# A change to a kernel

A Trainium2 kernel in Tile for eight cores. Each change is traced through the code before it is run; then its result is given, and at the end why.

## The inputs

From the reference program:

~~~python
D_MODEL = 1024
BATCH = 1
SEQ = 512
DEPTH = 1
M_HEADS = 4
M_V_WIDTH = 2 * D_MODEL
M_QK_WIDTH = D_MODEL
M_DV = M_V_WIDTH // M_HEADS
M_DK = M_QK_WIDTH // M_HEADS
M_CHUNK = 128
CONV_K = 4
A_HEADS = D_MODEL // 128
A_DH = 64
A_QK_WIDTH = A_HEADS * 2 * A_DH
A_V_WIDTH = A_HEADS * 2 * A_DH
Q_BLOCK = 128
REL_BUCKETS = 32
REL_MAX_DIST = 128
EPS = 1e-6
SPLITS = (M_QK_WIDTH, M_QK_WIDTH, M_V_WIDTH, M_V_WIDTH, M_V_WIDTH, M_HEADS, M_HEADS,
          A_QK_WIDTH, A_QK_WIDTH, A_V_WIDTH, A_V_WIDTH, D_MODEL, D_MODEL)
N_IN = 3 * M_QK_WIDTH - M_QK_WIDTH + 3 * M_V_WIDTH + 2 * M_HEADS + 2 * A_QK_WIDTH + 2 * A_V_WIDTH + 2 * D_MODEL
kernel_name = "hybrid_mlstm_diffattn_gated_block"
_drawn_inputs = setup_float32
def setup_float32(seed: int = 0) -> dict:
    key = jax.random.key(0)
    ks = jax.random.split(key, 24)
    nrm = jax.random.normal
    f32 = jnp.float32
    x = nrm(ks[0], (BATCH, SEQ, D_MODEL), f32)
    c = nrm(ks[1], (BATCH, D_MODEL), f32)
    norm_g = 1.0 + 0.05 * nrm(ks[2], (DEPTH, D_MODEL), f32)
    w_ada = 0.5 * D_MODEL ** -0.5 * nrm(ks[3], (DEPTH, D_MODEL, 3 * D_MODEL), f32)
    b_ada = 0.02 * nrm(ks[4], (DEPTH, 3 * D_MODEL), f32)
    w_in = D_MODEL ** -0.5 * nrm(ks[5], (DEPTH, D_MODEL, N_IN), f32)
    b_i = 0.1 * nrm(ks[6], (DEPTH, M_HEADS), f32)
    b_f = jnp.linspace(3.0, 6.0, M_HEADS, dtype=f32)[None] + 0.1 * nrm(ks[7], (DEPTH, M_HEADS), f32)
    b_if = jnp.concatenate([b_i, b_f], axis=-1)
    conv_w = CONV_K ** -0.5 * nrm(ks[8], (DEPTH, CONV_K, 2 * M_QK_WIDTH), f32)
    conv_b = 0.02 * nrm(ks[9], (DEPTH, 2 * M_QK_WIDTH), f32)
    mnorm_g = 1.0 + 0.05 * nrm(ks[10], (DEPTH, M_V_WIDTH), f32)
    w_proj_m = M_V_WIDTH ** -0.5 * nrm(ks[11], (DEPTH, M_V_WIDTH, D_MODEL), f32)
    lam_q1 = 0.1 * nrm(ks[12], (DEPTH, A_DH), f32)
    lam_k1 = 0.1 * nrm(ks[13], (DEPTH, A_DH), f32)
    lam_q2 = 0.1 * nrm(ks[14], (DEPTH, A_DH), f32)
    lam_k2 = 0.1 * nrm(ks[15], (DEPTH, A_DH), f32)
    anorm_g = 1.0 + 0.05 * nrm(ks[16], (DEPTH, A_V_WIDTH), f32)
    w_proj_a = A_V_WIDTH ** -0.5 * nrm(ks[17], (DEPTH, A_V_WIDTH, D_MODEL), f32)
    w_out = D_MODEL ** -0.5 * nrm(ks[18], (DEPTH, D_MODEL, D_MODEL), f32)
    rel_bias = 0.5 * nrm(ks[19], (REL_BUCKETS, A_HEADS), f32)
    final_g = 1.0 + 0.05 * nrm(ks[20], (D_MODEL,), f32)
    return {"x": x, "c": c, "norm_g": norm_g, "w_ada": w_ada, "b_ada": b_ada, "w_in": w_in,
            "b_if": b_if, "conv_w": conv_w, "conv_b": conv_b, "mnorm_g": mnorm_g, "w_proj_m": w_proj_m,
            "lam_q1": lam_q1, "lam_k1": lam_k1, "lam_q2": lam_q2, "lam_k2": lam_k2, "anorm_g": anorm_g,
            "w_proj_a": w_proj_a, "w_out": w_out, "rel_bias": rel_bias, "final_g": final_g}
def setup_float32(seed=0):
    import zlib
    import numpy as np
    out = dict(_drawn_inputs(seed))
    spreads = {}
    factors = {'norm_g': 5.159,
     'b_ada': 4.244,
     'conv_b': 186.133,
     'mnorm_g': 8.0,
     'lam_q1': 8.0,
     'lam_k1': 5.171,
     'lam_q2': 64.0,
     'lam_k2': 8.0,
     'anorm_g': 8.0,
     'rel_bias': 3.319}
    for name, (base, spread) in spreads.items():
        noise = np.random.default_rng([zlib.crc32(name.encode()), seed]).standard_normal(out[name].shape)
        drawn = base * np.exp(spread * noise) if base else spread * noise
        out[name] = __import__('jax').numpy.asarray(drawn.astype(out[name].dtype))
    for name, factor in factors.items():
        out[name] = (out[name] * factor).astype(out[name].dtype)
    return out
def setup_inputs():
    return {k: jnp.asarray(v).astype(jnp.bfloat16) for k, v in setup_float32(0).items()}
~~~

## The kernel

This version passes the check below.

~~~python
import math
import numpy as np
import concourse.bass as bass
from concourse import mybir
from concourse.kernels.custom_comms.operand import DstId, remote_transfer
from concourse.libnrt import PhysicalAddress, get_dma_mask_from_physical, logical_to_physical_core_id
BF = mybir.dt.bfloat16
F32 = mybir.dt.float32
I32 = mybir.dt.int32
ALU = mybir.AluOpType
ACT = mybir.ActivationFunctionType
AX = mybir.AxisListType
GROUPS = [list(range(8))]
EPS = 1e-6
BIG = 1e30
ALL8 = ("core_a", "core_b", "hbm")
def input_shard_spec():
    return {
        "w_ada": (None, None, ALL8),
        "b_ada": (None, ALL8),
        "mnorm_g": (None, ALL8),
        "anorm_g": (None, ALL8),
        "rel_bias": (None, ALL8),
    }
def _route(arm, rank):
    dst = arm.logical - arm.logical % 8 + rank
    phys = logical_to_physical_core_id(dst, arm.pa.node_id, trn_type="TRN2")
    return PhysicalAddress.from_phys(phys, arm.pa.node_id)
def _t5_bucket(n):
    max_exact = 16
    nf = np.maximum(n, 1).astype(np.float32)
    large = max_exact + (
        np.log(nf / np.float32(max_exact)) / np.float32(math.log(128 / max_exact)) * np.float32(16)
    ).astype(np.int32)
    large = np.minimum(large, 31)
    return np.where(n < max_exact, n, large)
def _const_pack():
    import ml_dtypes
    r = np.arange(128)
    ident = (r[:, None] == r[None, :]).astype(np.float32)
    anti = (r[:, None] == 127 - r[None, :]).astype(np.float32)
    tri = (r[:, None] <= r[None, :]).astype(np.float32)
    sel = ((r[:, None] % 32) == (r[None, :] % 32)).astype(np.float32) / 1024.0
    mask = np.where(r[:, None] > r[None, :], BIG, 0.0).astype(np.float32)
    pack = np.concatenate([ident, sel, anti, tri, mask], axis=1).astype(ml_dtypes.bfloat16)
    m = np.arange(640)
    rel = 511 - m
    oh = np.zeros((33, 640), np.float32)
    buck = _t5_bucket(np.maximum(rel, 0))
    for i in range(640):
        if rel[i] >= 0:
            oh[buck[i], i] = 1.0
        else:
            oh[32, i] = 1.0
    return pack, oh.astype(ml_dtypes.bfloat16)
def kernel(tc, ins, outs):
    nc = tc.nc
    pack_np, oh_np = _const_pack()
    pack_d = nc.inline_tensor(pack_np, name="cpack")
    oh_d = nc.inline_tensor(oh_np, name="onehot")
    pid = nc.sync.partition_id()
    hd = pid // 2
    pidv = nc.vector.partition_id()
    hdv = pidv // 2
    qoff = 256 * hd + 1024 * (pid % 2)
    chv = 2 * hdv + 8 * (pidv % 2)
    from contextlib import ExitStack
    with ExitStack() as st:
        P = st.enter_context(tc.tile_pool(name="sb", bufs=1))
        R2 = st.enter_context(tc.tile_pool(name="rot", bufs=2))
        PS = st.enter_context(tc.tile_pool(name="ps", bufs=1, space=bass.MemoryType.PSUM))
        ET = mybir.EngineType
        region = ExitStack()
        region.enter_context(tc.manual_schedule(engines={ET.PE, ET.Activation, ET.DVE, ET.SP}))
        DR = st.enter_context(tc.tile_pool(name="dr", bufs=1, space=bass.MemoryType.DRAM))
        def sb(shape, dt, name, tag=None):
            return P.tile(shape, dt, name=name, **({"tag": tag} if tag else {}))
        def pa(name):
            return PS.tile([128, 512], F32, name=name, tag="a", bufs=4)
        def pb(name):
            return PS.tile([128, 512], F32, name=name, tag="b", bufs=4)
        def bfv(t, b):
            return t[:].bitcast(BF).rearrange("p (b c) -> p b c", b=b)
        V, S, G, T = nc.vector, nc.scalar, nc.gpsimd, nc.tensor
        cp = sb([128, 640], BF, "cp")
        S.dma_start(out=cp[:, 0:256], in_=pack_d[:, 0:256])
        ident = cp[:, 0:128]
        anti = cp[:, 256:384]
        maskb = cp[:, 512:640]
        prm = sb([32, 128], BF, "prm")
        S.dma_start(out=prm[0:8, :], in_=ins["c"][0].rearrange("(r p) -> r p", p=128))
        ohs = sb([33, 640], BF, "ohs")
        tabc = sb([33, 1], BF, "tabc")
        V.memset(tabc[:], -BIG)
        xo = sb([64, 1024], BF, "xo")
        nc.sync.dma_start(out=xo[:], in_=ins["x"][0][bass.ds(64 * pid, 64), :])
        ada = sb([128, 8, 384], BF, "ada", "r6")
        adv = ins["w_ada"][0].rearrange("(k p) n -> p k n", p=128)
        S.dma_start(out=ada[:, 0:2, :], in_=adv[:, 0:2, :])
        S.dma_start(out=ada[:, 2:8, :], in_=adv[:, 2:8, :])
        nc.sync.dma_start(out=prm[8:16, :], in_=ins["norm_g"][0].rearrange("(r p) -> r p", p=128))
        nc.sync.dma_start(out=prm[16:19, :], in_=ins["b_ada"][0].rearrange("(r p) -> r p", p=128))
        xt = sb([128, 4, 1024], BF, "xt", "r8")
        xv = ins["x"][0].rearrange("(i p) n -> p i n", p=128)
        for i in range(4):
            nc.sync.dma_start(out=xt[:, i, :], in_=xv[:, i, :])
        ogs = [sb([128, 8, 256], BF, f"og{s}") for s in range(2)]
        for s in range(2):
            G.memset(ogs[s][0 : (64, 96)[s]], 0.0)
        warm = sb([128, 512], BF, "warm")
        V.memset(warm[:], 0.0)
        wt = sb([128, 1], F32, "wt")
        V.memset(wt[:], 0.0)
        S.activation(wt[:], wt[:], ACT.Exp)
        onesf = sb([128, 128], F32, "onesf")
        V.memset(onesf[:], 1.0)
        vext = sb([128, 4, 257], BF, "vext")
        V.memset(vext[:, :, 256:257], 1.0)
        raws = [sb([128, 515], BF, f"raw{f}") for f in range(2)]
        for f in range(2):
            V.memset(raws[f][:, 0:3], 0.0)
        zero4 = sb([128, 4], F32, "zero4")
        V.memset(zero4[:], 0.0)
        epsc = sb([128, 1], F32, "epsc")
        V.memset(epsc[:], EPS)
        lfp = sb([128, 4], F32, "lfp")
        V.memset(lfp[:, 0:1], 0.0)
        scr = sb([1, 16], F32, "scr")
        V.memset(scr[:, bass.ds(chv, 2)], 0.0)
        idf = sb([128, 128], F32, "idf")
        V.tensor_copy(idf[:], ident)
        self_ = sb([128, 128], F32, "self")
        V.tensor_copy(self_[:], cp[:, 128:256])
        def dummies(n, name):
            t = pb("warm" + name)
            for i in range(n):
                T.matmul(t[:], lhsT=warm[:, 0:128], rhs=warm[:], start=True, stop=True)
        def rsqrt(out, x, n, name, p=128, fill=()):
            fill = list(fill)
            def gap():
                if fill:
                    fill.pop(0)()
            y = R2.tile([p, n], F32, name="rq_y" + name, tag="rqy" + name)
            t = R2.tile([p, n], F32, name="rq_t" + name, tag="rqt" + name)
            xh = R2.tile([p, n], F32, name="rq_x" + name, tag="rqx" + name)
            V.tensor_scalar(y[:].bitcast(I32), x.bitcast(I32), -0.5, 1597463007.0, ALU.mult, ALU.add)
            V.tensor_scalar_mul(xh[:], x, -0.5)
            for it in range(2):
                if n == 1:
                    V.tensor_scalar(t[:], y[:], y[:], xh[:], ALU.mult, ALU.mult)
                else:
                    V.tensor_mul(t[:], y[:], y[:])
                    gap()
                    V.tensor_mul(t[:], t[:], xh[:])
                gap()
                V.scalar_tensor_tensor(out if it == 1 else y[:], t[:], 1.5, y[:], ALU.add, ALU.mult)
                if it == 0:
                    gap()
            while fill:
                gap()
        def gather(out_ap, in_ap, stream, pattern, rearr=False):
            with tc.collective(replica_groups=GROUPS, shared_outs=[out_ap], sems=1, stream=stream) as cc:
                (recv,) = cc.sems
                kw = {"rearrange": pattern} if rearr else {"repeat": pattern}
                inc = cc.remote_dma_broadcast_einops(out_ap, in_ap, remote_sem=recv, **kw)
                cc.wait_inc(recv, inc, acquire=[out_ap])
        dummies(7, "0")
        p = pb("prmt")
        T.transpose(bfv(p, 1)[:, 0, 0:8], prm[0:8, :], ident[0:8, 0:8])
        cc0 = sb([128, 8], F32, "cc0")
        V.tensor_copy(cc0[:], bfv(p, 1)[:, 0, 0:8])
        ch = sb([128, 8], F32, "ch")
        V.tensor_scalar_mul(ch[:], cc0[:], 0.5)
        th = sb([128, 8], F32, "cth")
        S.activation(th[:], cc0[:], ACT.Tanh, scale=0.5)
        xss = sb([64, 2], F32, "xss")
        j0 = R2.tile([64, 512], BF, name="jx0", tag="junk")
        S.activation(j0[:], xo[:, 0:512], ACT.Square, scale=1.0 / 32, accum_out=xss[:, 0:1])
        j1 = R2.tile([64, 512], BF, name="jx1", tag="junkv")
        V.scalar_tensor_tensor(
            j1[:], xo[:, 512:1024], 1.0 / 1024, xo[:, 512:1024], ALU.mult, ALU.mult, accum_out=xss[:, 1:2]
        )
        cact = sb([128, 8], F32, "cact")
        V.scalar_tensor_tensor(cact[:], th[:], 1.0, ch[:], ALU.add, ALU.mult)
        chl = sb([128, 8, 2], BF, "chl")
        V.tensor_copy(chl[:, :, 0], cact[:])
        xr = sb([64, 1], F32, "xr")
        V.tensor_scalar(xr[:], xss[:, 0:1], xss[:, 1:2], EPS, ALU.add, ALU.add)
        V.tensor_sub(chl[:, :, 1], cact[:], chl[:, :, 0])
        dummies(2, "a")
        mpk = sb([128, 67], F32, "mpk")
        rsqrt(xr[:], xr[:], 1, "x", p=64)
        p = pb("modp")
        for q in range(4):
            for j in range(3):
                c0 = 8 * j + 2 * q
                for k in range(2 * q, 2 * q + 2):
                    T.matmul(
                        p[:, c0 : c0 + 2],
                        lhsT=ada[:, k, 128 * j : 128 * j + 128],
                        rhs=chl[:, k, :],
                        start=k == 2 * q,
                        stop=k == 2 * q + 1,
                    )
            if q < 3:
                dummies(1, f"m{q}")
        pp = pb("prmt2")
        T.transpose(bfv(pp, 1)[:, 0, 0:19], prm[0:19, :], ident[0:19, 0:19])
        pc = sb([128, 19], F32, "pc")
        V.tensor_copy(pc[:], bfv(pp, 1)[:, 0, 0:19])
        msum = sb([128, 3], F32, "msum")
        V.reduce_sum(msum[:], p[:, 0:24].rearrange("p (j q) -> p j q", j=3), axis=AX.X)
        V.tensor_add(mpk[:, 64:67], msum[:], pc[:, 16:19])
        rrp = pb("rrp")
        T.matmul(rrp[:, 0:64], lhsT=xr[:].to_broadcast([64, 128]), rhs=idf[0:64, 0:64], start=True, stop=True)
        V.tensor_copy(mpk[:, 0:64], rrp[:, 0:64])
        modg = sb([128, 8, 67], F32, "modg")
        gather(modg[:], mpk[:], "mod", "R p f -> S p R f")
        rrep = modg[:, :, 0:64]
        wA = sb([128, 8, 1024], BF, "wA", "r16b")
        w_qk, w_qa, w_ka, w_vg = wA[:, :, 0:256], wA[:, :, 256:384], wA[:, :, 384:512], wA[:, :, 512:904]
        V.tensor_copy(w_vg[0:1, 0, 0:1], mpk[0:1, 64:65])
        xT = [pa(f"xT{i}") for i in range(4)]
        for i in range(4):
            for k in range(8):
                T.transpose(
                    bfv(xT[k // 2], 2)[:, k % 2, 128 * i : 128 * i + 128],
                    xt[:, i, 128 * k : 128 * k + 128],
                    ident,
                )
        dummies(3, "1")
        win = ins["w_in"][0].rearrange("(k p) n -> p k n", p=128)
        def wload(tile_ap, off, width, k0=0, k1=8):
            nc.sync.dma_start(out=tile_ap, in_=win[:, k0:k1, bass.ds(off, width)])
        wload(w_vg[:, 0:4, 0:256], 2048 + 256 * pid, 256, 0, 4)
        wload(w_vg[:, 0:4, 256:384], 10248 + 128 * pid, 128, 0, 4)
        nc.sync.dma_start(out=w_vg[:, :, 384:392], in_=win[:, :, 8192:8200])
        wload(w_vg[:, 4:8, 0:256], 2048 + 256 * pid, 256, 4, 8)
        wload(w_vg[:, 4:8, 256:384], 10248 + 128 * pid, 128, 4, 8)
        bif = sb([128, 8], BF, "bif")
        prm2 = sb([83, 128], BF, "prm2")
        rrow = sb([1, 640], BF, "rrow")
        TT = sb([128, 512], BF, "TT")
        lams = sb([128, 4, 64], BF, "lams")
        def lamload(i, n):
            nc.sync.dma_start(out=lams[:, i, :], in_=ins[n][0].partition_broadcast(128))
        wload(w_qk[:, 0:4, :], qoff, 256, 0, 4)
        nc.sync.dma_start(out=bif[:], in_=ins["b_if"][0].partition_broadcast(128))
        nc.sync.dma_start(out=tabc[0:32, :], in_=ins["rel_bias"][:, :])
        wload(w_qk[:, 4:8, :], qoff, 256, 4, 8)
        nc.sync.dma_start(out=ohs[:], in_=oh_d[:, :])
        nc.sync.dma_start(out=prm2[0:64, :], in_=ins["conv_w"][0].rearrange("t (r p) -> (t r) p", p=128))
        lamload(0, "lam_q1")
        wload(w_qa, 8200 + 128 * pid, 128)
        nc.sync.dma_start(out=prm2[64:80, :], in_=ins["conv_b"][0].rearrange("(r p) -> r p", p=128))
        nc.sync.dma_start(out=prm2[80:82, :], in_=ins["mnorm_g"][0].rearrange("(r p) -> r p", p=128))
        lamload(1, "lam_k1")
        wload(w_ka, 9224 + 128 * pid, 128)
        nc.sync.dma_start(out=prm2[82:83, :], in_=ins["anorm_g"][0].rearrange("(r p) -> r p", p=128))
        lamload(2, "lam_q2")
        nc.sync.dma_start(out=cp[:, 256:640], in_=pack_d[:, 256:640])
        lamload(3, "lam_k2")
        mod = sb([128, 24], F32, "mod")
        Acol = sb([128, 8], F32, "Acol")
        xrt = sb([128, 8, 512], F32, "xrt", "r16")
        hT = sb([128, 8, 512], BF, "hT")
        def xscale(k, r0, r1):
            V.tensor_mul(
                xrt[:, k, 64 * r0 : 64 * r1].rearrange("p (r t) -> p r t", t=64),
                bfv(xT[k // 2], 2)[:, k % 2, 64 * r0 : 64 * r1].rearrange("p (r t) -> p r t", t=64),
                rrep[:, r0:r1, :],
            )
        def hact(k, sl):
            return S.activation(
                hT[:, k, sl], xrt[:, k, sl], ACT.Identity, bias=mod[:, k : k + 1], scale=Acol[:, k : k + 1]
            )
        V.tensor_copy(mod[:].rearrange("p (r j) -> p r j", r=8), modg[:, :, 64:67])
        xscale(0, 0, 4)
        V.scalar_tensor_tensor(Acol[:], mod[:, 8:16], 1.0, pc[:, 8:16], ALU.add, ALU.mult)
        hact(0, slice(0, 256))
        xscale(0, 4, 8)
        hact(0, slice(256, 512))
        gb = sb([128, 8], BF, "gb")
        for k in range(1, 8):
            xscale(k, 0, 8)
            if k == 4:
                V.tensor_scalar_mul(gb[:], mod[:, 16:24], 0.5)
            if k in (1, 4, 7):
                lastv = V.tensor_scalar(
                    hT[:, k, :], xrt[:, k, :], Acol[:, k : k + 1], mod[:, k : k + 1], ALU.mult, ALU.add
                )
            else:
                lasts = hact(k, slice(0, 512))
        def proj_feat(w, c0, name):
            ps = pa(name)
            for k in range(8):
                T.matmul(ps[:], lhsT=w[:, k, c0 : c0 + 128], rhs=hT[:, k, :], start=k == 0, stop=k == 7)
            return ps
        def proj_tok(w, n, i, name):
            ps = pa(name)
            for k in range(8):
                T.matmul(
                    ps[:, 0:n],
                    lhsT=hT[:, k, 128 * i : 128 * i + 128],
                    rhs=w[:, k, 0:n],
                    start=k == 0,
                    stop=k == 7,
                )
            return ps
        vps = [pb(f"v{i}") for i in range(4)]
        def vmm(k, part, tiles):
            sl = (slice(0, 256), slice(256, 392))[part]
            for i in tiles:
                mm = T.matmul(
                    vps[i][:, sl],
                    lhsT=hT[:, k, 128 * i : 128 * i + 128],
                    rhs=w_vg[:, k, sl],
                    start=k == 0 and part == 0,
                    stop=k == 7,
                    skip_group_check=True,
                )
            return mm
        vmm(0, 0, (0, 1))
        vmm(0, 0, (2, 3))
        vmm(1, 0, range(4))
        vmm(0, 1, range(4))
        vmm(1, 1, range(4))
        grep = sb([128, 1024], BF, "grep")
        def gate_row(h):
            p = pa(f"grp{h}")
            for j in range(4):
                T.matmul(
                    p[:, 128 * j : 128 * j + 128],
                    lhsT=gb[:, 4 * h + j : 4 * h + j + 1].to_broadcast([128, 128]),
                    rhs=ident,
                    start=True,
                    stop=True,
                )
            S.copy(grep[:, 512 * h : 512 * h + 512], p[:])
        for k in range(2, 7):
            for part in range(2):
                vmm(k, part, range(4))
            if k in (4, 5):
                gate_row(k - 4)
        for i in range(4):
            for part in range(2):
                lastm = vmm(7, part, (i,))
        vas = sb([128, 4, 128], BF, "vas")
        gts = sb([128, 4, 8], F32, "gts")
        region.close()
        region.enter_context(tc.manual_schedule(engines={ET.PE, ET.Activation, ET.DVE, ET.SP}))
        region.enter_context(tc.issue_after(lasts.ins))
        region.enter_context(tc.issue_after(lastv.ins))
        region.enter_context(tc.issue_after(lastm.ins))
        for i in range(4):
            V.tensor_add(gts[:, i, :], vps[i][:, 384:392], bif[:])
        fi = sb([128, 4], F32, "fi")
        V.tensor_copy(fi[:], gts[:, :, bass.ds(hdv + 4, 1)].rearrange("p a b -> p (a b)"))
        fa = sb([128, 4], F32, "fa")
        V.scalar_tensor_tensor(fa[:], fi[:], -1.0, fi[:], ALU.mult, ALU.min)
        ii = sb([128, 4], F32, "ii")
        V.tensor_copy(ii[:], gts[:, :, bass.ds(hdv, 1)].rearrange("p a b -> p (a b)"))
        fe = sb([128, 4], F32, "fe")
        S.activation(fe[:], fa[:], ACT.Exp)
        f1 = sb([128, 4], F32, "f1")
        f2 = sb([128, 4], F32, "f2")
        fy = sb([128, 4], F32, "fy")
        fx = sb([128, 4], F32, "fx")
        lf = sb([128, 4], F32, "lf")
        V.tensor_scalar(f1[:], fe[:], 3.0, 6.0, ALU.mult, ALU.add)
        V.scalar_tensor_tensor(f2[:], fe[:], 6.0, fe[:], ALU.add, ALU.mult)
        V.tensor_mul(f1[:], f1[:], fe[:])
        V.tensor_scalar_add(f2[:], f2[:], 6.0)
        for i in range(4):
            S.copy(vext[:, i, 0:256], vps[i][:, 0:256])
            S.copy(vas[:, i, :], vps[i][:, 256:384])
        qaT = sb([128, 512], BF, "qaT")
        kaT = sb([128, 512], BF, "kaT")
        ps = proj_feat(w_qk, 0, "qk0")
        V.tensor_copy(raws[0][:, 3:515], ps[:])
        V.reciprocal(f2[:], f2[:])
        for c0 in (0, 320):
            p = pa("rp")
            T.matmul(p[0:1, 0:320], lhsT=tabc[:], rhs=ohs[:, c0 : c0 + 320], start=True, stop=True)
            S.copy(rrow[:, c0 : c0 + 320], p[0:1, 0:320])
        wG = sb([128, 8, 384], BF, "wG", "r6")
        wload(wG[:, :, 0:128], 11272 + 128 * pid, 128)
        w_o = sb([128, 8, 256], BF, "w_o")
        wload(w_o[:], 4096 + 256 * pid, 256)
        wload(wG[:, :, 128:256], 13320 + 128 * pid, 128)
        w_z = sb([128, 8, 256], BF, "w_z")
        wload(w_z[:], 6144 + 256 * pid, 256)
        rra = rrow[:]
        nc.sync.dma_start(out=TT[:], in_=bass.AP(tensor=rra.tensor, offset=rra.offset, ap=[[640, 1], [1, 128], [1, 512]]))
        wload(wG[:, :, 256:384], 12296 + 128 * pid, 128)
        wpv = ins["w_proj_m"][0].rearrange("(r f p) n -> p f r n", f=2, p=128)
        def bulk1(t, v, q):
            nc.sync.dma_start(out=t[:, 2 * q : 2 * q + 2, :], in_=v[:, 2 * q : 2 * q + 2, :])
        w_pm = [sb([128, 8, 1024], BF, f"w_pm{f}", "r16" if f == 0 else None) for f in range(2)]
        for q in range(3):
            bulk1(w_pm[0], wpv[:, 0], q)
        p = pb("prm2t")
        T.transpose(bfv(p, 1)[:, 0, 0:83], prm2[:, :], ident[0:83, 0:83])
        p2 = sb([128, 83], F32, "p2")
        V.tensor_copy(p2[:], bfv(p, 1)[:, 0, 0:83])
        cw = sb([128, 4, 2], F32, "cw")
        cwv = p2[:, 0:64].rearrange("p (t r) -> p t r", t=4)
        V.tensor_scalar_mul(cw[:], cwv[:, :, bass.ds(chv, 2)], 0.5)
        cb = sb([128, 2], F32, "cb")
        V.tensor_scalar_mul(cb[:], p2[:, bass.ds(chv + 64, 2)], 0.5)
        trif = sb([128, 128], F32, "trif")
        gcol = sb([128, 3], F32, "gcol")
        V.tensor_mul(fy[:], f1[:], f2[:])
        qkown = sb([128, 2, 512], BF, "qkown")
        qkx = sb([128, 2, 2, 512], BF, "qkx")
        accs = [R2.tile([128, 512], F32, name=f"cacc{f}", tag="cacc") for f in range(2)]
        def conv0(f):
            S.activation(
                accs[f][:], raws[f][:, 0:512], ACT.Identity, bias=cb[:, f : f + 1], scale=cw[:, 0, f : f + 1]
            )
        def convj(f, j):
            V.scalar_tensor_tensor(
                accs[f][:], raws[f][:, j : j + 512], cw[:, j, f : f + 1], accs[f][:], ALU.mult, ALU.add
            )
        def conv_silu(f):
            tq = R2.tile([128, 512], BF, name="tq", tag="tq")
            S.activation(tq[:], accs[f][:], ACT.Tanh)
            return V.scalar_tensor_tensor(qkown[:, f, :], tq[:], 1.0, accs[f][:], ALU.add, ALU.mult)
        conv0(0)
        S.activation(fx[:], fy[:], ACT.Exp)
        convj(0, 1)
        V.scalar_tensor_tensor(f2[:], fe[:], 1.0, fx[:], ALU.add, ALU.add)
        V.scalar_tensor_tensor(f1[:], fe[:], 1.0, fx[:], ALU.add, ALU.subtract)
        convj(0, 2)
        V.reciprocal(f2[:], f2[:])
        convj(0, 3)
        V.scalar_tensor_tensor(f1[:], f1[:], 2.0, f2[:], ALU.mult, ALU.mult)
        ps = proj_feat(w_qk, 128, "qk1")
        S.copy(raws[1][:, 3:515], ps[:])
        conv0(1)
        V.tensor_copy(trif[:], cp[:, 384:512])
        convj(1, 1)
        V.tensor_add(fy[:], fy[:], f1[:])
        conv_silu(0)
        convj(1, 2)
        V.scalar_tensor_tensor(lf[:], fi[:], 0.0, fy[:], ALU.min, ALU.subtract)
        convj(1, 3)
        V.tensor_tensor_scan(lfp[:, 1:4], lf[:, 0:3], zero4[:, 0:3], 0.0, ALU.add, ALU.add)
        ps = proj_feat(w_qa, 0, "qa")
        S.mul(qaT[:], ps[:], 0.125)
        nlam = sb([128, 1], F32, "nlam")
        lj = sb([128, 2, 64], F32, "lj")
        ls = sb([128, 2], F32, "ls")
        le = sb([128, 2], F32, "le")
        for i in range(2):
            V.tensor_mul(lj[:, i, :], lams[:, 2 * i, :], lams[:, 2 * i + 1, :])
        V.reduce_sum(ls[:], lj[:], axis=AX.X)
        V.tensor_scalar_mul(gcol[:, 0:2], p2[:, 80:82], 0.5)
        V.tensor_scalar_mul(gcol[:, 2:3], p2[:, 82:83], 0.5 * 0.8)
        lastc = conv_silu(1)
        ps = proj_feat(w_ka, 0, "ka")
        S.activation(le[:], ls[:], ACT.Exp)
        lastk = S.copy(kaT[:], ps[:])
        pls = {}
        def bias(i):
            W = 128 * (i + 1)
            pls[i] = [(pa if i == 0 else pb)(f"L{i}{m}") for m in range(2)]
            for m in range(2):
                T.matmul(pls[i][m][:, 0:W], lhsT=anti, rhs=TT[:, 384 - 128 * i : 512], start=True, stop=False)
        Fp = pa("Fp")
        arp = pa("arep")
        zap = pa("za")
        za = sb([128, 4, 128], BF, "za")
        def zamm(i):
            for k in range(8):
                T.matmul(
                    zap[:, 128 * i : 128 * i + 128],
                    lhsT=hT[:, k, 128 * i : 128 * i + 128],
                    rhs=wG[:, k, 0:128],
                    start=k == 0,
                    stop=k == 7,
                )
        zamm(0)
        zamm(1)
        T.matmul(Fp[:, 0:4], lhsT=trif[:], rhs=lf[:], start=True, stop=False)
        T.matmul(Fp[:, 0:4], lhsT=onesf[:], rhs=lfp[:], start=False, stop=True)
        zamm(2)
        zamm(3)
        bias(3)
        V.scalar_tensor_tensor(nlam[:], le[:, 1:2], -(0.8 - 0.6), le[:, 0:1], ALU.add, ALU.subtract)
        Fc = sb([128, 4], F32, "Fc")
        tza = sb([128, 512], BF, "tza")
        S.activation(tza[:], zap[:], ACT.Tanh, scale=0.5)
        ac = sb([128, 4], F32, "ac")
        V.tensor_copy(Fc[:], Fp[:, 0:4])
        V.tensor_sub(ac[:], ii[:], Fc[:])
        ahl = sb([128, 4, 2], BF, "ahl")
        V.tensor_copy(ahl[:, :, 0], ac[:])
        V.tensor_sub(ahl[:, :, 1], ac[:], ahl[:, :, 0])
        nm = sb([128, 4, 2], F32, "nm")
        ll = sb([128, 4, 2], F32, "ll")
        rl = sb([128, 4, 2], F32, "rl")
        dgs, pts = {}, {}
        def logits(i):
            W = 128 * (i + 1)
            pl = pls[i]
            for m in range(2):
                T.matmul(
                    pl[m][:, 0:W],
                    lhsT=qaT[64 * m : 64 * m + 64, 128 * i : 128 * i + 128],
                    rhs=kaT[64 * m : 64 * m + 64, 0:W],
                    start=False,
                    stop=True,
                )
        def combine(i):
            W = 128 * (i + 1)
            V.reciprocal(rl[:, i, :], ll[:, i, :])
            cc_ = R2.tile([128, 1], F32, name="cc_", tag="cc_")
            V.scalar_tensor_tensor(cc_[:], ll[:, i, 0:1], rl[:, i, 1:2], nlam[:], ALU.mult, ALU.mult)
            dg = sb([128, 128], BF, f"dg{i}")
            V.tensor_scalar_mul(dg[:], ident, cc_[:])
            dgs[i] = dg
        aT = sb([128, 4, 4, 128], BF, "aT")
        def atrans(i):
            tp = pb(f"at{i}")
            for kb in range(i + 1):
                for m, r in ((0, ident), (1, dgs[i][:])):
                    T.matmul(
                        tp[:, 128 * kb : 128 * kb + 128],
                        lhsT=pts[i, m][:, 128 * kb : 128 * kb + 128],
                        rhs=r,
                        start=m == 0,
                        stop=m == 1,
                    )
            W = 128 * (i + 1)
            S.copy(aT[:, i, 0 : i + 1, :].rearrange("p a b -> p (a b)"), tp[:, 0:W])
        bulk1(w_pm[0], wpv[:, 0], 3)
        w_pa = sb([128, 8, 1024], BF, "w_pa", "r16b")
        V.tensor_copy(w_pa[0:1, 0, 0:1], qkown[0:1, 1, 0:1])
        for q in range(4):
            bulk1(w_pa, ins["w_proj_a"][0].rearrange("(k p) n -> p k n", p=128), q)
        for q in range(4):
            bulk1(w_pm[1], wpv[:, 1], q)
        w_out = sb([128, 8, 1024], BF, "w_out")
        wov = ins["w_out"][0].rearrange("(k p) n -> p k n", p=128)
        fg = sb([128, 256], BF, "fg")
        for q in range(4):
            nc.sync.dma_start(
                out=fg[32 * q : 32 * q + 32, :],
                in_=ins["final_g"][256 * q : 256 * q + 256].partition_broadcast(32),
            )
        region.close()
        with tc.collective(replica_groups=GROUPS, shared_outs=[qkx[:]], sems=1, stream="qk") as cc:
            (recv,) = cc.sems
            for arm in tc.SwitchCoreId([ET.Pool], n=256):
                rank = arm.logical % 8
                sends = []
                for to, mask in ((rank ^ 1, 0x00FF), (rank, 0xFF00)):
                    dst = _route(arm, to)
                    sends.append(
                        remote_transfer(
                            dst_ids=[DstId(rid=dst.rid, pnc=dst.pnc)],
                            dma_engine_mask=mask,
                            remote_sem=recv.sem,
                            src=qkown[:].rearrange("p f t -> p (f t)"),
                            dst=qkx[:, rank % 2].rearrange("p f t -> p (f t)"),
                        )
                    )
                cc.remote_dma_fused(sends)
            cc.wait_inc(recv, 16, acquire=[qkx[:]])
        region.enter_context(tc.manual_schedule(engines={ET.PE, ET.Activation, ET.DVE, ET.SP}))
        Pm, last, Es = [], {}, {}
        M = sb([128, 512], F32, "M")
        Md = sb([128, 4, 128], F32, "Md")
        def reduce(i, m):
            V.reduce_max(nm[:, i, m : m + 1], pls[i][m][:, 0 : 128 * (i + 1)], axis=AX.X, negate=True)
        def expo(i, m):
            pt = sb([128, 128 * (i + 1)], BF, f"pt{i}{m}")
            S.activation(
                pt[:],
                pls[i][m][:, 0 : 128 * (i + 1)],
                ACT.Exp,
                bias=nm[:, i, m : m + 1],
                accum_out=ll[:, i, m : m + 1],
            )
            pts[i, m] = pt
        def Erest(j):
            if j not in Es:
                Es[j] = R2.tile([128, 512], BF, name="E", tag="E")
            if j < 3:
                last["E"] = S.activation(
                    Es[j][:, 128 : 512 - 128 * j], M[:, 128 * (j + 1) : 512], ACT.Exp, bias=ac[:, j : j + 1], scale=-1.0
                )
        def Ediag(j):
            last["E"] = S.activation(Es[j][:, 0:128], Md[:, j, :], ACT.Exp, bias=ac[:, j : j + 1], scale=-1.0)
        Sp = {}
        def score(j):
            Sp[j] = ps = pa(f"S{j}")
            W = 512 - 128 * j
            for kk in range(2):
                T.matmul(
                    ps[:, 0:W],
                    lhsT=qkx[:, 1, kk, 128 * j : 128 * j + 128],
                    rhs=qkx[:, 0, kk, 128 * j : 512],
                    start=kk == 0,
                    stop=kk == 1,
                )
        def pmul(j):
            W = 512 - 128 * j
            o = sb([128, W], BF, f"P{j}")
            last["P"] = V.scalar_tensor_tensor(o[:], Sp[j][:, 0:W], 1.0 / 16, Es[j][:, 0:W], ALU.mult, ALU.mult)
            Pm.append(o)
        to = sb([128, 4, 256], BF, "to")
        op_ = {}
        def oproj(i):
            if i % 2 == 0:
                op_[i // 2] = pa(f"o{i}")
            c0 = 256 * (i % 2)
            for k in range(8):
                T.matmul(
                    op_[i // 2][:, c0 : c0 + 256],
                    lhsT=hT[:, k, 128 * i : 128 * i + 128],
                    rhs=w_o[:, k, 0:256],
                    start=k == 0,
                    stop=k == 7,
                )
        def otanh(n):
            S.activation(to[:, 2 * n : 2 * n + 2, :].rearrange("p a b -> p (a b)"), op_[n][:], ACT.Tanh, scale=0.5)
        hr = [sb([128, 8, 64], BF, f"hr{f}") for f in range(3)]
        hown = [sb([128, 8, 64], BF, f"hown{f}") for f in range(3)]
        def share(f, src, dst, name):
            gather(dst[:], src[:], name, "R P S F -> S P R F", rearr=True)
        zs = sb([128, 4, 256], BF, "zs")
        zev = {}
        def zproj(i):
            ps = proj_tok(w_z, 256, i, f"z{i}")
            tz = R2.tile([128, 256], BF, name="tz", tag="tz")
            S.activation(tz[:], ps[:, 0:256], ACT.Tanh, scale=0.5)
            zev[i] = lambda: V.scalar_tensor_tensor(zs[:, i, :], tz[:], 1.0, ps[:, 0:256], ALU.add, ALU.mult)
        l2e = sb([128, 4], F32, "l2e")
        mc = sb([128, 4], F32, "mc")
        em = sb([128, 4], F32, "em")
        jm = [R2.tile([128, 128], F32, name="jm", tag="jm") for i in range(4)]
        def mdiag(i):
            V.scalar_tensor_tensor(
                jm[i][:], M[:, 128 * i : 128 * i + 128], 1.0, idf[:], ALU.mult, ALU.mult, accum_out=mc[:, i : i + 1]
            )
        logits(3)
        for i in range(4):
            for j in range(2):
                T.matmul(
                    arp[:, 128 * i : 128 * i + 128],
                    lhsT=ahl[:, i, j : j + 1].to_broadcast([128, 128]),
                    rhs=ident,
                    start=j == 0,
                    stop=j == 1,
                )
        bias(2)
        logits(2)
        oproj(0)
        for m in range(2):
            reduce(3, m)
            expo(3, m)
        reduce(2, 0)
        expo(2, 0)
        V.tensor_tensor_scan(M[:], arp[:], warm[:], 0.0, ALU.max, ALU.max)
        for i in range(4):
            G.tensor_add(Md[:, i, :], M[:, 128 * i : 128 * i + 128], maskb)
        Erest(0)
        reduce(2, 1)
        expo(2, 1)
        V.scalar_tensor_tensor(za[:].rearrange("p a b -> p (a b)"), tza[:], 1.0, zap[:], ALU.add, ALU.mult)
        combine(3)
        oproj(1)
        otanh(0)
        bias(1)
        bias(0)
        logits(1)
        logits(0)
        Ediag(0)
        for i in (1, 0):
            for m in range(2):
                reduce(i, m)
                expo(i, m)
        combine(2)
        oproj(2)
        atrans(3)
        score(0)
        oproj(3)
        pmul(0)
        combine(1)
        combine(0)
        Erest(1)
        Ediag(1)
        atrans(2)
        score(1)
        pmul(1)
        otanh(1)
        atrans(1)
        score(2)
        Erest(2)
        Ediag(2)
        for i in range(4):
            mdiag(i)
        pmul(2)
        atrans(0)
        zproj(0)
        Erest(3)
        Ediag(3)
        ao = pb("ao")
        for i in (3, 2, 1, 0):
            for kb in range(i + 1):
                T.matmul(
                    ao[:, 128 * i : 128 * i + 128], lhsT=aT[:, i, kb, :], rhs=vas[:, kb, :], start=kb == 0, stop=kb == i
                )
        score(3)
        pmul(3)
        V.scalar_tensor_tensor(l2e[:], ll[:, :, 0], EPS, ll[:, :, 0], ALU.mult, ALU.mult)
        V.tensor_add(mc[:], mc[:], Fc[:])
        S.activation(em[:], mc[:], ACT.Exp, scale=-1.0)
        zev[0]()
        tgr = [sb([128, 8, 64], BF, f"tgr{n}") for n in "am"]
        def gate(n, c0):
            ps = pb("g" + "am"[n])
            for k in range(8):
                T.matmul(ps[:], lhsT=wG[:, k, c0 : c0 + 128], rhs=hT[:, k, :], start=k == 0, stop=k == 7)
            t = sb([128, 8, 64], BF, "tg" + "am"[n])
            S.activation(t[:].rearrange("p r t -> p (r t)"), ps[:], ACT.Tanh, scale=0.5)
            share(0, t, tgr[n], "g" + "am"[n])
        tgt = [sb([128, 2, 256], BF, f"tgt{n}") for n in "am"]
        def gate_rows(n):
            tp = pb("gt" + "am"[n])
            for s in range(2):
                for j in range(2):
                    for q in range(4):
                        c0 = 256 * s + 128 * j
                        T.transpose(
                            tp[:].bitcast(BF)[32 * q : 32 * q + 32, c0 : c0 + 128],
                            tgr[n][:, 2 * q + j, 32 * s : 32 * s + 32],
                            ident,
                            tile_position=(0, 32 * q),
                        )
            S.copy(tgt[n][:].rearrange("p s c -> p (s c)"), tp[:].bitcast(BF)[:, 0:512])
        up = sb([128, 4, 256], BF, "up")
        def zmul(i):
            V.tensor_mul(zs[:, i, :], zs[:, i, :], up[:, i, :])
        uss = sb([128, 4], F32, "uss")
        dn = sb([128, 4], F32, "dn")
        region.close()
        region.enter_context(tc.manual_schedule(engines={ET.PE, ET.Activation, ET.DVE, ET.SP}))
        pn = [pa(f"n{i}") for i in range(4)]
        for i in range(4):
            for j in range(i + 1):
                T.matmul(
                    pn[i][:, 0:257],
                    lhsT=Pm[j][:, 128 * (i - j) : 128 * (i - j) + 128],
                    rhs=vext[:, j, :],
                    start=j == 0,
                    stop=j == i,
                )
        oss = sb([128, 4], F32, "oss")
        with tc.issue_after(last["E"].ins):
            for i in range(4):
                jk = R2.tile([128, 128], BF, name="jk2", tag="junk")
                S.activation(jk[:], ao[:, 128 * i : 128 * i + 128], ACT.Square, accum_out=oss[:, i : i + 1])
        def ugate(i):
            V.scalar_tensor_tensor(up[:, i, :], to[:, i, :], 1.0, pn[i][:, 0:256], ALU.add, ALU.mult)
            jk = R2.tile([128, 256], BF, name="jk", tag="junk")
            S.activation(jk[:], up[:, i, :], ACT.Square, accum_out=uss[:, i : i + 1])
        def den(i, part):
            if part == 0:
                V.tensor_scalar(dn[:, i : i + 1], pn[i][:, 256:257], -1.0, em[:, i : i + 1], ALU.mult, ALU.max)
            else:
                V.tensor_max(dn[:, i : i + 1], dn[:, i : i + 1], pn[i][:, 256:257])
        with tc.issue_after(last["P"].ins):
            ugate(0)
        ugate(1)
        r2 = sb([128, 4], F32, "r2")
        V.scalar_tensor_tensor(r2[:], oss[:], 1.0 / 128, l2e[:], ALU.mult, ALU.add)
        rsqrt(
            r2[:],
            r2[:],
            4,
            "s",
            fill=[lambda: ugate(2), lambda: ugate(3)] + [lambda i=i, q=q: den(i, q) for q in range(2) for i in range(4)],
        )
        V.tensor_copy(w_out[0:1, 0, 0:1], uss[0:1, 3:4])
        bulk1(w_out, wov, 0)
        V.tensor_scalar_min(dn[:], dn[:], 1e18)
        d2e = sb([128, 4], F32, "d2e")
        V.scalar_tensor_tensor(d2e[:], dn[:], 4 * EPS, dn[:], ALU.mult, ALU.mult)
        wa = sb([128, 4, 128], BF, "wa")
        for i in range(4):
            V.scalar_tensor_tensor(
                wa[:, i, :], ao[:, 128 * i : 128 * i + 128], r2[:, i : i + 1], za[:, i, :], ALU.mult, ALU.mult
            )
        V.tensor_copy(w_out[0:1, 2, 0:1], wa[0:1, 3, 0:1])
        for q in range(1, 3):
            bulk1(w_out, wov, q)
        ssg = sb([128, 8, 4], F32, "ssg")
        gather(ssg[:], uss[:], "ss", "R p f -> S p R f")
        gate(0, 128)
        zproj(1)
        tp = pb("hat")
        for i in range(4):
            T.transpose(bfv(tp, 8)[:, i, :], wa[:, i, :], ident)
        S.mul(hown[2][:].rearrange("p r t -> p (r t)"), tp[:].bitcast(BF)[:, 0:512], gcol[:, 2:3])
        share(2, hown[2], hr[2], "h2")
        zproj(2)
        zproj(3)
        gate(1, 256)
        sst = sb([128, 4], F32, "sst")
        sc = sb([128, 4], F32, "sc")
        dsc = sb([128, 4, 128], BF, "dsc")
        for h in range(2):
            V.scalar_tensor_tensor(
                sst[:],
                ssg[:, bass.ds(2 * hdv + h, 1), :].rearrange("p a b -> p (a b)"),
                1.0 / 512,
                d2e[:] if h == 0 else sst[:],
                ALU.mult,
                ALU.add,
            )
        fills = [lambda: zmul(0)]
        for i in (1, 2):
            fills += [zev[i], lambda i=i: zmul(i)]
        rsqrt(sc[:], sst[:], 4, "s", fill=fills)
        for i in range(4):
            V.tensor_scalar_mul(dsc[:, i, :], ident, sc[:, i : i + 1])
        def wscale(k):
            V.tensor_mul(w_out[:, k, :], w_out[:, k, :], grep[:])
        zev[3]()
        zmul(3)
        for f in range(2):
            tp = pb(f"hmt{f}")
            for i in range(4):
                T.matmul(
                    tp[:, 128 * i : 128 * i + 128],
                    lhsT=zs[:, i, 128 * f : 128 * f + 128],
                    rhs=dsc[:, i, :],
                    start=True,
                    stop=True,
                )
            S.mul(hown[f][:].rearrange("p r t -> p (r t)"), tp[:], gcol[:, f : f + 1])
            share(f, hown[f], hr[f], f"h{f}")
        S.dma_start(out=w_out[:, 6:8, :], in_=wov[:, 6:8, :])
        def tok_mm(ps, lhs, w, s, rs, start, stop):
            for r in rs:
                for q in range(4):
                    T.matmul(
                        ps[32 * q : 32 * q + 32, 0:256],
                        lhsT=lhs(r),
                        rhs=w[:, r, 256 * q : 256 * q + 256],
                        start=start and r == rs[0],
                        stop=stop and r == rs[-1],
                        skip_group_check=True,
                        tile_position=(0, 32 * q),
                    )
        R8 = list(range(8))
        def hsl(f, s):
            return lambda r: hr[f][:, r, 32 * s : 32 * s + 32]
        for k in range(6):
            wscale(k)
        psa = [pa(f"psa{s}") for s in range(2)]
        y12 = sb([128, 2, 2, 256], BF, "y12")
        for s in range(2):
            tok_mm(psa[s], hsl(2, s), w_pa, s, R8, True, True)
        gate_rows(0)
        S.activation(wt[:], wt[:], ACT.Abs_reciprocal_sqrt)
        for s in range(2):
            V.scalar_tensor_tensor(y12[:, s, 0, :], tgt[0][:, s, :], 1.0, psa[s][:, 0:256], ALU.add, ALU.mult)
        for k in range(6, 8):
            wscale(k)
        psm = [pa(f"psm{s}") for s in range(2)]
        yT = sb([128, 2, 2, 128], BF, "yT")
        def ymix(s):
            V.scalar_tensor_tensor(y12[:, s, 1, :], tgt[1][:, s, :], 1.0, psm[s][:, 0:256], ALU.add, ALU.mult)
        def ytrans(s):
            tp = pb(f"yTp{s}")
            for j in range(2):
                for b in range(2):
                    for c in range(4):
                        c0 = 128 * j + 32 * c
                        T.matmul(
                            tp[32 * c : 32 * c + 32, 128 * j : 128 * j + 128],
                            lhsT=y12[:, s, b, c0 : c0 + 32],
                            rhs=ident,
                            start=b == 0,
                            stop=b == 1,
                            skip_group_check=True,
                            tile_position=(0, 32 * c),
                        )
            S.copy(yT[:, s, :, :].rearrange("p j t -> p (j t)"), tp[:, 0:256])
        ops, fsp = {}, {}
        fss = sb([128, 2], F32, "fss")
        oo = [sb([128, 256], BF, f"oo{s}") for s in range(2)]
        ov = outs[0][0].rearrange("(r s t) (q n) -> s q t r n", t=32, s=2, q=4)
        ogb = [sb([128, 8, 256], BF, f"ogb{s}", t) for s, t in enumerate(("r8", "r6"))]
        near = (64, 96)
        def collect(s):
            hi = slice(near[s], 128)
            los = [slice(a, a + 32) for a in range(0, near[s], 32)]
            outs_ = [ogb[s][hi]] + [ogs[s][lo] for lo in los]
            with tc.collective(replica_groups=GROUPS, shared_outs=outs_, sems=1 + len(los), stream=f"out{s}") as cc:
                rb, *recvs = cc.sems
                for arm in tc.SwitchCoreId([ET.Pool], n=256):
                    rank = arm.logical % 8
                    dst = _route(arm, 0)
                    def mask(r):
                        return get_dma_mask_from_physical(_route(arm, r).phys, dst.phys)
                    for lo, recv in zip(los, recvs):
                        cc.remote_dma_fused(
                            [
                                remote_transfer(
                                    dst_ids=[DstId(rid=dst.rid, pnc=dst.pnc)],
                                    dma_engine_mask=mask(rank),
                                    remote_sem=recv.sem,
                                    src=oo[s][lo],
                                    dst=ogs[s][lo, rank, :],
                                )
                            ]
                        )
                    inc = cc.remote_dma_broadcast_einops(
                        ogb[s][hi], oo[s][hi], remote_sem=rb, repeat="R p f -> S p R f"
                    )
                    cc.wait_inc(rb, inc, acquire=[ogb[s][hi]])
                    if rank == 0:
                        for lo, recv in zip(los, recvs):
                            cc.wait_inc(recv, sum(mask(r).bit_count() for r in range(8)), acquire=[ogs[s][lo]])
        def residual(s):
            ops[s] = pa(f"ops{s}")
            for q in range(4):
                T.matmul(
                    ops[s][32 * q : 32 * q + 32, 0:256],
                    lhsT=ident[0:64, 32 * s : 32 * s + 32],
                    rhs=xo[:, 256 * q : 256 * q + 256],
                    start=True,
                    stop=False,
                    skip_group_check=True,
                    tile_position=(0, 32 * q),
                )
        def outmm(s, g0, g1):
            for g in range(g0, g1):
                j, q0 = divmod(g, 4)
                for q in range(4):
                    T.matmul(
                        ops[s][32 * q : 32 * q + 32, 0:256],
                        lhsT=yT[:, s, j, 32 * q0 : 32 * q0 + 32],
                        rhs=w_out[:, 2 * q0 + j, 256 * q : 256 * q + 256],
                        start=False,
                        stop=g == 7,
                        skip_group_check=True,
                        tile_position=(0, 32 * q),
                    )
        def squares(s):
            jk = R2.tile([128, 256], BF, name="jk3", tag="junk")
            S.activation(jk[:], ops[s][:, 0:256], ACT.Square, accum_out=fss[:, s : s + 1])
            V.tensor_mul(og[:], ops[s][:, 0:256], fg[:])
        fr = sb([128, 2], F32, "fr")
        og = sb([128, 256], F32, "og")
        def fnorm(s):
            p = pb(f"fssp{s}")
            for c in range(4):
                T.matmul(
                    p[32 * c : 32 * c + 32, 0:1],
                    lhsT=self_[:, 32 * c : 32 * c + 32],
                    rhs=fss[:, s : s + 1],
                    start=True,
                    stop=True,
                    skip_group_check=True,
                    tile_position=(0, 32 * c),
                )
            S.activation(fr[:, s : s + 1], p[:, 0:1], ACT.Abs_reciprocal_sqrt, bias=epsc[:])
            V.tensor_scalar_mul(oo[s][:], og[:], fr[:, s : s + 1])
        tok_mm(psm[0], hsl(0, 0), w_pm[0], 0, R8, True, False)
        tok_mm(psm[1], hsl(0, 1), w_pm[0], 1, R8, True, False)
        gate_rows(1)
        tok_mm(psm[0], hsl(1, 0), w_pm[1], 0, R8, False, True)
        ymix(0)
        residual(0)
        tok_mm(psm[1], hsl(1, 1), w_pm[1], 1, R8[:4], False, False)
        ytrans(0)
        tok_mm(psm[1], hsl(1, 1), w_pm[1], 1, R8[4:], False, True)
        ymix(1)
        outmm(0, 0, 5)
        ytrans(1)
        outmm(0, 5, 8)
        residual(1)
        squares(0)
        outmm(1, 0, 2)
        fnorm(0)
        outmm(1, 2, 8)
        squares(1)
        fnorm(1)
        region.close()
        collect(0)
        collect(1)
        region.enter_context(tc.manual_schedule(engines={ET.Activation, ET.SP}))
        order = [(0, 0, 0), (0, 1, 1), (0, 2, 0), (0, 3, 1), (1, 0, 0), (1, 3, 1), (1, 1, 0), (1, 2, 1)]
        for s, q, e in order:
            (nc.sync, S)[e].dma_start(
                out=ov[s, q], in_=(ogs if 32 * q < near[s] else ogb)[s][32 * q : 32 * q + 32, :, :]
            )
        region.close()
~~~

## The check

Each version is built for the chip and then run in the instruction-level simulator with its race detector on. The run must end, and the outputs must be finite and agree with the reference within bounds. A version can fail by a data race, a semaphore race, a deadlock, NaN or inf, wrong values, a read of memory that it has not written, or a refusal by the build. The simulator fills memory that was never written with NaN and refuses most reads of bytes that still belong to an earlier tile. Tile gives a tile its slot at its first write; tiles of one tag take their slots in the order in which the code first writes them, while other ready work may be reordered; a deadlock over slots is found when the kernel is built.

## Change 1, to the kernel above

~~~diff
--- before.py
+++ after.py
@@ -106,7 +106,7 @@
             nc.sync.dma_start(out=xt[:, i, :], in_=xv[:, i, :])
         ogs = [sb([128, 8, 256], BF, f"og{s}") for s in range(2)]
         for s in range(2):
-            G.memset(ogs[s][0 : (64, 96)[s]], 0.0)
+            G.memset(ogs[s][0 : (64, 128)[s]], 0.0)
         warm = sb([128, 512], BF, "warm")
         V.memset(warm[:], 0.0)
         wt = sb([128, 1], F32, "wt")
@@ -896,13 +896,16 @@
         oo = [sb([128, 256], BF, f"oo{s}") for s in range(2)]
         ov = outs[0][0].rearrange("(r s t) (q n) -> s q t r n", t=32, s=2, q=4)
         ogb = [sb([128, 8, 256], BF, f"ogb{s}", t) for s, t in enumerate(("r8", "r6"))]
-        near = (64, 96)
+        near = (64, 128)
         def collect(s):
             hi = slice(near[s], 128)
             los = [slice(a, a + 32) for a in range(0, near[s], 32)]
-            outs_ = [ogb[s][hi]] + [ogs[s][lo] for lo in los]
-            with tc.collective(replica_groups=GROUPS, shared_outs=outs_, sems=1 + len(los), stream=f"out{s}") as cc:
-                rb, *recvs = cc.sems
+            far = near[s] < 128
+            outs_ = [ogs[s][lo] for lo in los] + [ogb[s][hi]] * far
+            with tc.collective(
+                replica_groups=GROUPS, shared_outs=outs_, sems=len(los) + far, stream=f"out{s}"
+            ) as cc:
+                recvs = cc.sems
                 for arm in tc.SwitchCoreId([ET.Pool], n=256):
                     rank = arm.logical % 8
                     dst = _route(arm, 0)
@@ -920,10 +923,12 @@
                                 )
                             ]
                         )
-                    inc = cc.remote_dma_broadcast_einops(
-                        ogb[s][hi], oo[s][hi], remote_sem=rb, repeat="R p f -> S p R f"
-                    )
-                    cc.wait_inc(rb, inc, acquire=[ogb[s][hi]])
+                    if far:
+                        rb = recvs[len(los)]
+                        inc = cc.remote_dma_broadcast_einops(
+                            ogb[s][hi], oo[s][hi], remote_sem=rb, repeat="R p f -> S p R f"
+                        )
+                        cc.wait_inc(rb, inc, acquire=[ogb[s][hi]])
                     if rank == 0:
                         for lo, recv in zip(los, recvs):
                             cc.wait_inc(recv, sum(mask(r).bit_count() for r in range(8)), acquire=[ogs[s][lo]])
@@ -996,7 +1001,7 @@
         collect(0)
         collect(1)
         region.enter_context(tc.manual_schedule(engines={ET.Activation, ET.SP}))
-        order = [(0, 0, 0), (0, 1, 1), (0, 2, 0), (0, 3, 1), (1, 0, 0), (1, 3, 1), (1, 1, 0), (1, 2, 1)]
+        order = [(0, 0, 0), (0, 1, 1), (0, 2, 0), (0, 3, 1), (1, 0, 0), (1, 1, 1), (1, 2, 0), (1, 3, 1)]
         for s, q, e in order:
             (nc.sync, S)[e].dma_start(
                 out=ov[s, q], in_=(ogs if 32 * q < near[s] else ogb)[s][32 * q : 32 * q + 32, :, :]
~~~

### Trace

1. The hunks, in order.
 - Memset: `(64, 96)[s]` becomes `(64, 128)[s]`, so `ogs[1]` is zeroed on all 128 partitions by GpSimd.
 - `near = (64, 128)`: for s=1, `hi` becomes `slice(128, 128)` and `los` gains `slice(96, 128)`.
 - `far`, `outs_`, `sems`: the local quadrants now come first, the broadcast quadrant is conditional, and the semaphore list is used whole as `recvs`.
 - Broadcast: it now stands under `if far`, with `rb = recvs[len(los)]`.
 - `order`: for s=1 the sequence becomes q = 0, 1, 2, 3 on SP, ACT, SP, ACT.

2. Memset. `ogs` tiles are declared `sb([128, 8, 256], BF, f"og{s}")`, so the slot already spans 128 partitions and 4096 bytes each. Partitions 0 to 127 are in bounds, and GpSimd writing SBUF is legal. SBUF use does not grow. The added 32 partitions are written early and locally, before anything reads them.

3. `collect(0)` by hand. `near[0]` = 64, `hi` = 64:128, `los` = [0:32, 32:64], `far` = True. `outs_` is two `ogs[0]` pieces plus `[ogb[0][hi]] * True`, three in all. `sems` = 2 + True = 3. `recvs[0]` and `recvs[1]` serve the two point-to-point quadrants; `zip(los, recvs)` stops after two pairs. `rb = recvs[2]` serves the broadcast. Before, `rb` was index 0 and the others followed it. Every core runs the same code, so the renumbering is the same on each. No semaphore serves two purposes: the broadcast increments only index 2, and the rank 0 waits use only 0 and 1.

4. `collect(1)` by hand. `far` = False and `los` = [0:32, 32:64, 64:96, 96:128]. `sems` = 4 + False = 4. `outs_` is four `ogs[1]` pieces followed by an empty list. Each core sends four transfers, from `oo[1][lo]` to `ogs[1][lo, rank, :]` on rank 0. For rank 0 the source goes to its own slot 0; for rank 3 to slot 3; for rank 7 to slot 7. The eight slots of 256 columns fill the [32, 8, 256] quadrant, and no two senders overlap.

5. Semaphore values on rank 0. For each of four quadrants the wait is `sum(mask(r).bit_count() for r in range(8))`, which adds the engines each sender uses. Quadrant 3 has its own `recvs[3]`, so its increments cannot fill another quadrant's count. The Trainium skill's DMA page says a partial count shows nothing about which bytes landed and warns against one semaphore for several buffers; here the wait is for the total of all eight senders, and the consumer needs the whole quadrant, so the sum reaches its value only when every share has posted.

6. Does a nonzero rank hang or race, now that it has no `wait_inc` in stream `out1`? Its arm issues four sends and leaves. Nothing sends into its `ogs[1]`, because `dst = _route(arm, 0)` always names rank 0. Its `recvs` therefore stay untouched, and no wait there can starve. Its output DMAs for s=1 read only the local zeros of step 2, which the widened memset now supplies for partitions 96 to 127 too. Without that hunk they would be unwritten bytes. The first three quadrants already had this form on those cores.

7. Can zeros in the other cores' outputs be wrong values? Before the change ranks 1 to 7 already stored zeros from `ogs` for quadrants 0 to 2 of s=1 and 0, 1 of s=0, and that version agrees with the reference. A full result existed only on rank 0, so the check cannot require complete outputs from the other cores. On rank 0 quadrant 3 now arrives in `ogs[1][96:128]` in the same layout `[p, r, f]` that the broadcast `R p f -> S p R f` gave.

8. Can a remote write on rank 0 overtake the memset of partitions 96 to 127? That quadrant is listed in `shared_outs`, and the collective's ready signal is what peers wait for. The same declaration covers 0:96. The body of the collective is not printed, but the `qk` stream shows `remote_dma_fused` used without any broadcast.

9. Sources. `oo[1]` is written by `V.tensor_scalar_mul(oo[s][:], ...)` in `fnorm(1)` over all 128 partitions, before `collect(1)`. Nothing rewrites `oo[1]` afterwards, so an unfinished send has no later writer to race with.

10. Output reads. For s=1, `32 * q < 128` holds for q = 0 to 3, so all four stores take `ogs[1]`. On rank 0 each of the four was acquired after its count. For s=0, q = 2 and 3 still take `ogb[0]`, acquired by the `rb` wait. SP and ACT each issue four stores over disjoint output ranges, so their mutual order is immaterial.

11. `ogb[1]` is still declared with tag `"r6"` but is never written or read. With slots given at first write, it takes none, and it is the last tile of that tag after `ada` and `wG`. No slot wait arises.

12. One expression still touches it: `[ogb[s][hi]] * far` evaluates `ogb[1][slice(128, 128)]` before multiplying by False. The result is an empty view that is discarded; `oo[s][hi]` is not evaluated for s=1. Whether tile indexing refuses an empty slice is not on the printed lines. The index 128 equals the size, so under ordinary slice rules it yields zero rows. This remains a residual build risk.

13. Weighing. The semaphore assignment, slots, counts and store sources agree. The riskiest new access is rank 0's store of `ogs[1][96:128]`, closed by `cc.wait_inc(recv, sum(...), acquire=[ogs[s][lo]])` with its fourth semaphore; for the other ranks the widened memset closes it. The empty slice is the main remaining doubt, ahead of a collective rule about arms without waits. The forecast is that the version should pass.

Verdict before the run: it passes the check (chance of passing: 73 in 100).

### Result

The version passed the check.

## Why change 1 passed

A near version read memory that it had not written, or went out of bounds:

~~~text
concourse.bass_interp.WorkerFailure: Worker process crashed during simulation: 2 (exit code 1), 3 (exit code 1), 5 (exit code 1), 6 (exit code 1), 7 (exit code 1), 8 (exit code 1)
Worker 2 raised RuntimeError: Attempt to read data for sbuf tensor og1_131 (id: 14) accessed memory that's uninitialized
(The other workers' errors are in this exception's `raised`, and on stderr.)
~~~

From that version to this one:

~~~diff
--- before.py
+++ after.py
@@ -107,5 +107,5 @@
         ogs = [sb([128, 8, 256], BF, f"og{s}") for s in range(2)]
         for s in range(2):
-            G.memset(ogs[s][0 : (64, 96)[s]], 0.0)
+            G.memset(ogs[s][0 : (64, 128)[s]], 0.0)
         warm = sb([128, 512], BF, "warm")
         V.memset(warm[:], 0.0)
~~~

The easiest place to break was the store of `ogs[1]` quadrant 3 on the seven cores other than rank 0. With `near = (64, 128)` that quadrant is no longer filled by the broadcast into `ogb[1]`. Each core sends it with `dst = _route(arm, 0)`, so only rank 0 receives it, yet every core stores `ogs[1][96:128]`, because `32 * q < near[s]` holds for q = 3.

What those cores read is then their own memset. `G.memset(ogs[s][0 : (64, 128)[s]], 0.0)` covers 96:128. With the old bound 96 workers 2, 3, 5, 6, 7 and 8 of the near version crashed; the one error printed, worker 2's, is a read of "sbuf tensor og1_131" in memory that is "uninitialized". The message names only the tensor, but the code reads `ogs[1]` only in the four final stores, and of these only q = 3 reads partitions 96 to 127. The memset bound is the one line that differs. The rule, that a store from unwritten SBUF bytes is refused, comes from the message.

On rank 0 the bytes arrive under a fourth semaphore, and `acquire=[ogs[s][lo]]` makes the store wait for all eight senders. `wait_inc` itself holds no engine. It is announced only in rank 0's arm; on the other cores the join pads the count, so their stores are not stranded. The broadcast for s=0 takes the last index, apart from the indices that `zip(los, recvs)` uses.

On a chip. No chip run of this version is shown, and a pass in the simulator leaves that open.

The trace in hindsight. The forecast was right. Step 6 decided it: it named the widened memset as what supplies partitions 96 to 127 on ranks 1 to 7, and said that without it they would be unwritten, which the near version's run shows. One clause of step 6 is wrong as written: "Its `recvs` therefore stay untouched" holds for remote increments only, because the join pads the other arms up to rank 0's count. That padding is also the reason its claim that no wait can starve lacked, since the stores after the join wait for the largest count over the arms. Step 8 rested on the collective's unprinted body, and step 12 left open whether an empty slice is refused; the pass settles for the build that `ogb[1][128:128]` is accepted, and the detector reported no race for step 8's remote writes.

To carry over. When a buffer region changes from a broadcast to sends aimed at one rank, while every core still stores it, check that a local write covers exactly that region on the cores that receive nothing.
